# A change to a kernel

A Trainium2 kernel in raw Bass. Each change is traced through the code before it is run; then its result is given, and at the end why.

## The inputs

From the reference program:

~~~python
D_MODEL = 1024
BATCH = 1
SEQ = 1024
DEPTH = 1
D_MIX = D_MODEL
NSA_HEADS = 8
NSA_KV_HEADS = 2
NSA_HEAD_DIM = 64
NSA_WIDTH = NSA_HEADS * NSA_HEAD_DIM
NSA_KV_WIDTH = NSA_KV_HEADS * NSA_HEAD_DIM
CMP_LEN = 32
CMP_STRIDE = 16
CMP_HIDDEN = 2 * NSA_HEAD_DIM
SLC_BLOCK = 64
SLC_TOPN = 16
WINDOW = 512
Q_BLOCK = 128
HG_HEADS = 4
HG_KEY_DIM = 128
HG_VAL_DIM = 128
HG_WIDTH = HG_HEADS * HG_VAL_DIM
HG_CHUNK = 64
ROPE_THETA = 500000.0
ROT_DIM = NSA_HEAD_DIM // 4
D_FF = 4 * D_MODEL
EPS = 1e-6
NEG = -1e30
IN_SPLITS = (NSA_WIDTH, NSA_KV_WIDTH, NSA_KV_WIDTH, NSA_KV_WIDTH, NSA_KV_WIDTH,
             NSA_KV_WIDTH, NSA_KV_WIDTH, NSA_HEADS * 3,
             HG_HEADS * HG_KEY_DIM, HG_HEADS * HG_KEY_DIM, HG_WIDTH, HG_WIDTH)
D_IN = sum(IN_SPLITS)
kernel_name = 'hymba_nsa_hgrn2_block'
_drawn_inputs = setup_inputs
def setup_inputs(seed: int = 0) -> dict:
    key = jax.random.key(seed)
    ks = jax.random.split(key, 18)
    f32 = jnp.float32
    def w(k, shape, fan_in):
        return jax.random.normal(k, shape, f32) * fan_in ** -0.5
    def gain(k, shape):
        return 1.0 + 0.02 * jax.random.normal(k, shape, f32)
    L = DEPTH
    return {
        'x': jax.random.normal(ks[0], (BATCH, SEQ, D_MODEL), f32),
        'attn_norm': gain(ks[1], (L, D_MODEL)),
        'w_in': w(ks[2], (L, D_MODEL, D_IN), D_MODEL),
        'q_norm': gain(ks[3], (L, NSA_HEAD_DIM)),
        'k_norm': gain(ks[4], (L, NSA_HEAD_DIM)),
        'cmp_pe_k': 0.02 * jax.random.normal(ks[5], (L, CMP_LEN, NSA_HEAD_DIM), f32),
        'cmp_w1_k': w(ks[6], (L, CMP_LEN * NSA_HEAD_DIM, CMP_HIDDEN), CMP_LEN * NSA_HEAD_DIM),
        'cmp_w2_k': w(ks[7], (L, CMP_HIDDEN, NSA_HEAD_DIM), CMP_HIDDEN),
        'cmp_pe_v': 0.02 * jax.random.normal(ks[8], (L, CMP_LEN, NSA_HEAD_DIM), f32),
        'cmp_w1_v': w(ks[9], (L, CMP_LEN * NSA_HEAD_DIM, CMP_HIDDEN), CMP_LEN * NSA_HEAD_DIM),
        'cmp_w2_v': w(ks[10], (L, CMP_HIDDEN, NSA_HEAD_DIM), CMP_HIDDEN),
        'nsa_out_norm': gain(ks[11], (L, NSA_WIDTH)),
        'hgrn_lb': 0.5 * jax.random.normal(ks[12], (L + 1, HG_HEADS * HG_KEY_DIM), f32),
        'hgrn_out_norm': gain(ks[13], (L, HG_VAL_DIM)),
        'w_out': w(ks[14], (L, D_MIX, D_MODEL), D_MIX),
        'mlp_norm': gain(ks[15], (L, D_MODEL)),
        'w_mlp_in': w(ks[16], (L, D_MODEL, D_FF), D_MODEL),
        'w_mlp_out': w(ks[17], (L, D_FF, D_MODEL), D_FF),
    }
def setup_inputs(seed=0):
    import zlib
    import numpy as np
    out = dict(_drawn_inputs(seed))
    spreads = {}
    factors = {'attn_norm': 3.052,
     'q_norm': 7.249,
     'k_norm': 8.0,
     'cmp_pe_k': 47.903,
     'nsa_out_norm': 36.96,
     'hgrn_out_norm': 7.829,
     'mlp_norm': 11.148,
     'cmp_pe_v': 8.0}
    for name, (base, spread) in spreads.items():
        noise = np.random.default_rng([zlib.crc32(name.encode()), seed]).standard_normal(out[name].shape)
        drawn = base * np.exp(spread * noise) if base else spread * noise
        out[name] = __import__('jax').numpy.asarray(drawn.astype(out[name].dtype))
    for name, factor in factors.items():
        out[name] = (out[name] * factor).astype(out[name].dtype)
    return out
~~~

## The kernel

This version passes the check below. Parts that the changes do not touch are left out, as marked.

~~~python
import numpy as np
import concourse.bass as bass
from concourse import mybir
F32 = mybir.dt.float32
F32R = mybir.dt.float32r
BF16 = mybir.dt.bfloat16
I32 = mybir.dt.int32
ALU = mybir.AluOpType
ACT = mybir.ActivationFunctionType
AX = mybir.AxisListType.X
P = 128
S = 1024
D = 1024
NT = S // P
KC = D // P
NH, NG, DK = 8, 2, 64
HPG = NH // NG
CMP_LEN, CMP_STRIDE = 32, 16
NCMP = (S - CMP_LEN) // CMP_STRIDE + 1
NCP = NCMP + 1
CMP_STEPS = CMP_LEN // 2
WIN_T = 512 // P
HH = 4
FF = 4096
BW = 512
EPS = 1e-6
NEG = -1e30
Q0, KC0, VC0, KS0, VS0, KW0, VW0, GT0 = 0, 512, 640, 768, 896, 1024, 1152, 1280
NSAW = 1304
HQ0, HI0 = NSAW, NSAW + 1024
NHEADCOL = KW0 // DK + NG
TAIL = NSAW - 2 * BW
LEVELS = [64, 32, 16, 8, 4, 2, 1]
NF = FF // BW
def as_bf16(a):
    return np.ascontiguousarray((a.view(np.uint32) >> 16).astype(np.uint16))
def constants():
    pos = np.arange(S, dtype=np.float32)
    inv = (np.float32(500000.0) ** (-np.arange(0, 16, 2, dtype=np.float32) / np.float32(16))).astype(np.float32)
    ang = (pos[:, None] * inv[None, :]).astype(np.float32)
    rope = np.concatenate([np.cos(ang), np.sin(ang)], axis=1).astype(np.float32)
    i = np.arange(P)
    eye = np.eye(P, dtype=np.float32)
    masks = np.zeros((P, 3 * P), np.float32)
    masks[:, 0:P] = eye
    masks[:, P:2 * P] = np.where(i[None, :] <= i[:, None], 0.0, NEG)
    masks[:, 2 * P:] = np.where(i[None, :] > i[:, None], 0.0, NEG)
    t = (np.arange(NT)[:, None] * P + i[None, :])
    end = np.arange(NCP) * CMP_STRIDE + CMP_LEN - 1
    ok = (end[None, None, :] <= t[:, :, None]) & (np.arange(NCP) < NCMP)[None, None, :]
    cmask = np.where(ok, 0.0, NEG).transpose(1, 0, 2).reshape(P, NT * NCP).astype(np.float32)
    valid = (t >= CMP_LEN - 1).T.astype(np.float32)
    tree = np.zeros((P, (len(LEVELS) + 1) * P), np.int32)
    for n, b in enumerate(LEVELS):
        same = (i[:, None] // (2 * b)) == (i[None, :] // (2 * b))
        tree[:, n * P:(n + 1) * P] = same & (i[:, None] % (2 * b) < b) & (i[None, :] % (2 * b) >= b)
    tree[:, len(LEVELS) * P:] = np.eye(P)
    return {"c_rope": rope, "c_eye": eye, "c_masks": as_bf16(masks), "c_cmask": as_bf16(cmask),
            "c_valid": np.ascontiguousarray(valid), "c_tree": tree}
class Steps:
    def __init__(self, sem):
        self.sem, self.base, self.n = sem, 0, 0
    def mark(self, ins):
        self.n += 1
        return ins.then_inc(self.sem, 1)
    def now(self):
        return self.base + self.n
    def wait(self, eng):
        eng.wait_ge(self.sem, self.now())
    def enter(self, trip, per):
        self.start, self.per = self.base + self.n, per
        self.base, self.n = trip * per + self.start, 0
    def leave(self, trips):
        assert self.n == self.per, (self.n, self.per)
        self.base, self.n = self.start + trips * self.per, 0
# ... lines 76 to 115 left out
    def place(self):
        last = [-1] * S_BANKS
        self.banks, self.before = [], []
        for j, (kind, _, _, tiles) in enumerate(self.items):
            choices = [[b] for b in range(S_BANKS)] if len(tiles) <= 4 else [[b, b + 1] for b in range(S_BANKS - 1)]
            mine = min(choices, key=lambda c: (any(self.output_near(last[b], j) for b in c), max(last[b] for b in c)))
            self.banks.append(mine)
            self.before.append([last[b] for b in mine if last[b] >= 0])
            for b in mine:
                last[b] = j
    def output_near(self, u, j):
        near = u >= 0 and self.items[u][0] == "cmp" and j < u + AHEAD + 3
        return near
    def pair(self, j):
        hh, k = divmod(j, self.per_head)
        return NT * hh + (k - 1) // 2
    def pair_end(self, n):
        return (NT + 1) * (n // NT) + 2 + n % NT
    def _prep(self, hh):
        self.prep[hh] = [len(self.groups), len(self.groups) + 1]
        for half in range(2):
            self.groups.append(dict(item=None, hh=hh, half=half, n=4))
PREP_AT = 9
NEXT_AT = 27
FIRST = 10
PT_SLOTS = 10
P_SLOTS = 4
AHEAD = 3
S_BANKS = 4
T_BANK = 4
O_BANK = 6
D_SLOTS, E_SLOTS, X_SLOTS = 4, 3, 4
A_BANKS = (0, 1, 5, 6)
def program(nc, x, attn_norm, w_in, q_norm, k_norm, cmp_pe_k, cmp_w1_k, cmp_w2_k, cmp_pe_v, cmp_w1_v,
# ... lines 150 to 152 left out
    base = (nc.sbuf_base + 31) // 32 * 32
    def sb(name, shape, dt, offset=None):
        if offset is None:
            n = 2 if dt == BF16 else 4
            for k in shape[1:]:
                n *= k
            n = (n + 31) // 32 * 32
            offset = at["small"]
            at["small"] += n
        return nc.alloc_sbuf_tensor_at(name, list(shape), dt, offset=base + offset)
    HT_H = sb("hT_high", [P, KC, S], F32R, 0)
    HT_L = sb("hT_low", [P, KC, S], F32R, 32768)
    RING = 4
    w_raw = sb("w_raw", [P, RING, BW], F32, 65536)
    w_high = sb("w_high", [P, RING, BW], F32R, 73728)
    w_low = sb("w_low", [P, RING, BW], F32R, 81920)
    NSA_AT, FM_AT, HV_AT = 90112, 131840, 164608
# ... lines 170 to 182 left out
    KS_H = sb("k_high", [P, 2, NG, S], F32R, 0)
    KS_L = sb("k_low", [P, 2, NG, S], F32R, 16384)
    QT = sb("q_stack", [P, 2, S], F32R, 32768)
# ... lines 186 to 202 left out
    hst = sb("hgrn_state", [P, BW], F32, 53248)
    hDe = sb("hgrn_dend", [P, BW], F32, 55296)
    hEe = sb("hgrn_eend", [P, 2, BW], F32, 57344)
    hone = sb("hgrn_reset", [P, 2 * BW], F32, 61440)
    x1 = sb("x1", [P, NT, D], F32, FM_AT)
    row2 = sb("mixed_rows", [P, 2, D], F32, 197376)
    h1_H = sb("hidden_high", [P, 4, S], F32R, NSA_AT)
    h1_L = sb("hidden_low", [P, 4, S], F32R, NSA_AT + 16384)
    relu = sb("relu", [P, 4, BW], F32, HV_AT)
    relu2 = sb("relu_squared", [P, 4, BW], F32, HV_AT + 8192)
    junk2 = sb("squares2", [P, 2, D], F32, HV_AT + 16384)
    gain2 = sb("mlp_gain", [P, D], F32, HV_AT + 24576)
    rope = sb("rope", [P, NT, 16], F32)
    eye = sb("eye", [P, P], F32)
    qg = sb("q_gain", [P, DK], F32)
    kg = sb("k_gain", [P, DK], F32)
    gates = sb("gates", [P, NT, 24], F32)
# ... lines 220 to 236 left out
    ps = nc.alloc_psum_tensor("ps", [P, 8, BW], F32)
    ps_bf = None
    def sem(name):
        return nc.alloc_semaphore(name)
# ... lines 241 to 243 left out
    w_loaded = [sem(f"w_loaded{i}") for i in range(RING)]
    w_highs = sem("w_highs")
    w_split = sem("w_split")
    w_used = sem("w_used")
# ... lines 248 to 315 left out
    res_out = sem("residual_out")
    wo_full = sem("w_out_full")
    sum2_ready = sem("sum2_ready")
    m1_full = sem("hidden_full")
    m1_out = sem("hidden_out")
    sqd = sem("hidden_squared")
    h_high = sem("hidden_high_ready")
    h_low = sem("hidden_low_ready")
    m2_full = sem("mlp_out_full")
    out_sent = sem("out_sent")
    waits_passed = [sem("pool_waits_passed"), sem("dve_waits_passed")]
    NCONST = 12
    def stand_alone(eng):
        eng.sem_inc(waits_passed[eng is nc.vector])
    chunk_no = {"sp": 0, "pool": 0, "pe": 0}
    def load_chunk(eng, n, j, src, width=BW, first=False):
        if not first:
            eng.wait_ge(w_split, n + j - RING + 1)
        eng.dma_start(w_raw[:, j % RING, 0:width], src).then_inc(w_loaded[j % RING], 16)
    def split_chunk(eng, n, n4, j, width=BW, first=False):
        s = j % RING
        eng.wait_ge(w_loaded[s], (n4 + j // RING + 1) * 16)
        if not first:
            eng.wait_ge(w_used, n + j - RING + 1)
        stand_alone(eng)
        eng.tensor_copy(w_high[:, s, 0:width], w_raw[:, s, 0:width]).then_inc(w_highs, 1)
        eng.wait_ge(w_highs, n + j + 1)
        eng.tensor_tensor(w_low[:, s, 0:width], w_raw[:, s, 0:width],
                          w_high[:, s, 0:width].bitcast(F32), ALU.subtract).then_inc(w_split, 1)
    def three_passes(out_ap, a_hl, b_hl, first, last):
        ins = None
        for n, (i, j) in enumerate(((0, 0), (0, 1), (1, 0))):
            ins = nc.tensor.matmul(out_ap, a_hl[i], b_hl[j], start=first and n == 0, stop=last and n == 2)
        return ins
    def chunk_signals(ins, b, k, full):
        if b == 7:
            ins.then_inc(w_used, 1)
        elif k == KC - 1:
            ins.then_inc(full, 1)
    def rows_chunk(pe, n, j, width, full, bank_free=None):
        s, k = j % RING, j % KC
        pe.wait_ge(w_split, n + j + 1)
        for t in range(NT):
            if k == 0 and bank_free is not None:
                bank_free(t)
            a = [h[:, k, t * P:(t + 1) * P] for h in (HT_H, HT_L)]
            b = [w[:, s, 0:width] for w in (w_high, w_low)]
            chunk_signals(three_passes(ps[:, t, 0:width], a, b, k == 0, k == KC - 1), t, k, full)
    def cols_chunk(pe, n, j, full, bank_free=None):
        s, k = j % RING, j % KC
        pe.wait_ge(w_split, n + j + 1)
        for b in range(8):
            c, half = divmod(b, 2)
            if k == 0 and bank_free is not None:
                bank_free(b)
            a = [w[:, s, c * P:(c + 1) * P] for w in (w_high, w_low)]
            r = [h[:, k, half * BW:(half + 1) * BW] for h in (HT_H, HT_L)]
            chunk_signals(three_passes(ps[:, b, :], a, r, k == 0, k == KC - 1), b, k, full)
    def transpose_rows(pe, r, t, src):
        pe.wait_ge(rows_ready, NT * r + t + 1)
        for j in range(2):
            n = 2 * t + j
            if n >= 4:
                pe.wait_ge(rows_low, 16 * r + n - 3)
            for q in range(4):
                c = 4 * j + q
                ins = nc.tensor.transpose(ps[:, n % 4, q * P:(q + 1) * P], src[:, t % 2, c * P:(c + 1) * P], eye[:])
            ins.then_inc(rowsT_done, 1)
    def hT_slice(h, j, t):
        return h[:, 4 * j:4 * j + 4, t * P:(t + 1) * P]
    def bank4(b):
        return ps[:, b, :].rearrange("p (q c) -> p q c", q=4)
    def high_half(act, r, n, j, t):
        act.wait_ge(rowsT_done, 16 * r + n + 1)
        nc.scalar.activation(hT_slice(HT_H, j, t), bank4(n % 4), ACT.Copy).then_inc(rows_high, 1)
    def low_half(dve, r, n, j, t):
        dve.wait_ge(rows_high, 16 * r + n + 1)
        nc.vector.tensor_tensor(hT_slice(HT_L, j, t), bank4(n % 4), hT_slice(HT_H, j, t).bitcast(F32),
                                ALU.subtract).then_inc(rows_low, 1)
    def high_rows(act, r, t):
        for j in range(2):
            high_half(act, r, 2 * t + j, j, t)
    def low_rows(dve, r, t):
        for j in range(2):
            low_half(dve, r, 2 * t + j, j, t)
# ... lines 401 to 404 left out
    def cols_of(a, b):
        return [x[:, a:b] for x in norm_bufs]
    def table_for(act, func):
        act.activation(unused[:], eps[:], func)
    def root_act(act, bufs, width):
        sums, _, log, root = bufs
        n = roots["act"] = roots["act"] + 1
        act.activation(log, sums, ACT.Ln, bias=eps[:, 0:1], scale=1.0 / width).then_inc(logs_ready, 1)
        act.wait_ge(logs_ready, n)
        act.activation(root, log, ACT.Exp, scale=-0.5).then_inc(root_ready, 1)
# ... lines 415 to 429 left out
    CW = NCMP + 2
    hid_all = [ps[:, 5 + kv, 0:NG * CW].rearrange("p (g n) -> p g n", g=NG) for kv in range(2)]
    hid_ps = [h[:, :, 0:NCMP] for h in hid_all]
    def pair_tokens(eng_copy, kv, b):
        for g in range(NG):
            for a in range(2):
                eng_copy(pairs[a * DK:(a + 1) * DK, kv, g, b * BW // 2:(b + 1) * BW // 2],
                         ps[g * DK:(g + 1) * DK, 1 + 2 * kv + b, a:BW:2]).then_inc(tok_pairs[b], 1)
    it = Items()
    def key_stack(tensor, m):
        return tensor[:, m // 4, (m // 2) % 2, (m % 2) * BW:(m % 2 + 1) * BW]
    def stack_half(pe, m, slot, half):
        for q in range(4):
            ins = nc.tensor.transpose(ps[:, T_BANK + m % 2, q * P:(q + 1) * P],
                                      stage[:, slot, 4 * half + q, :, :].rearrange("p a d -> p (a d)"), eye[:])
        ins.then_inc(t_full, 1)
    def scores_view(j):
        w = len(it.items[j][3]) * P
        b = it.banks[j]
        return ps[:, b[0], 0:w] if w <= BW else ps[:, b[0]:b[0] + 2, 0:w // 2]
    def pt_free(eng, m, ib):
        n = it.groups[m]["ptn"] - PT_SLOTS
        if n >= 0:
            old = [u for u in it.groups if u.get("ptn") == n][0]
            eng.wait_ge(pv_done, ib + (old["item"] + 1))
    def tree_halves(ap, b):
        v = ap.rearrange("p (n c) -> p n c", c=2 * b)
        return v[:, :, 0:b], v[:, :, b:2 * b]
    def per_head(ap):
        return ap.rearrange("p (h t) -> p h t", h=HH)
    ngain = nsa[:, 0, KC0:KC0 + BW]
    hgain = nsa[:, 0, KW0:KW0 + P]
    junk_mix = [nsa[:, 5 + i, KC0:KC0 + BW] for i in range(2)]
    w_in0 = w_in[0]
    blocks = [(2 * BW, TAIL), (0, BW), (BW, BW), (HQ0, BW), (HQ0 + BW, BW), (HI0, BW), (HI0 + BW, BW)]
    W_OUT_AT = 8 * len(blocks)
    MLP_AT = W_OUT_AT + 16
    with nc.Block() as block:
        @block.sync
        def _(sp):
            for t in range(NT):
                sp.dma_start(x_in[:, t, :], x[0, t * P:(t + 1) * P, :]).then_inc(x_loaded[t], 16)
            for j in range(KC):
                load_chunk(sp, 0, j, w_in0[j * P:(j + 1) * P, 2 * BW:NSAW], TAIL, first=j < RING)
            for pair, col0 in enumerate((0, HQ0, HI0)):
                if pair == 2:
                    sp.wait_ge(prep_done, 1)
                    for kv, w in enumerate((cmp_w1_k, cmp_w1_v)):
                        sp.dma_start(w1[:, kv, :, :], w[0].rearrange("(s p) h -> p s h", p=P)).then_inc(c2_loaded, 16)
                with sp.Fori(0, 2) as i:
                    n = (i + (1 + 2 * pair)) * KC
                    for j in range(KC):
                        load_chunk(sp, n, j, w_in0[j * P:(j + 1) * P, bass.ds(i * BW + col0, BW)])
            sp.wait_ge(w_used, 8 * len(blocks))
            sp.dma_start(masks[:], c_masks.bitcast(BF16)).then_inc(m_loaded, 16)
            sp.dma_start(cmask[:], c_cmask.bitcast(BF16)).then_inc(m_loaded, 16)
            sp.wait_ge(o_free, 72)
            sp.dma_start(tree[:, :, :].rearrange("p n t -> p (n t)"), c_tree).then_inc(t_loaded, 16)
            sp.dma_start(ngain, nsa_out_norm[0].partition_broadcast(P)).then_inc(g_loaded, 16)
            sp.dma_start(hgain, hgrn_out_norm[0].partition_broadcast(P)).then_inc(g_loaded, 16)
            for blk in range(2):
                for k in range(KC):
                    if blk == 0 and k == RING:
                        sp.wait_ge(st_ready, NT + 1)
                        for t in range(NT):
                            sp.dma_start(x1[:, t, :], x[0, t * P:(t + 1) * P, :]).then_inc(x2_loaded, 16)
                    load_chunk(sp, W_OUT_AT, blk * KC + k, w_out[0, k * P:(k + 1) * P, blk * BW:(blk + 1) * BW])
            sp.wait_ge(rows_ready, 2 * NT)
            sp.dma_start(gain2[:], mlp_norm[0].partition_broadcast(P)).then_inc(g2_loaded, 16)
            with sp.Fori(0, NF) as i:
                for j in range(KC):
                    load_chunk(sp, i * 16 + MLP_AT, j, w_mlp_in[0, j * P:(j + 1) * P, bass.ds(i * BW, BW)])
                for j in range(KC):
                    half, fc = divmod(j, 4)
                    load_chunk(sp, i * 16 + MLP_AT, KC + j,
                               w_mlp_out[0, bass.ds(i * BW + fc * P, P), half * BW:(half + 1) * BW])
            for t in range(NT):
                sp.wait_ge(res_out, 16 * (NF + 1) - NT + t + 1)
                sp.dma_start(out[0, t * P:(t + 1) * P, :], x1[:, t, :]).then_inc(out_sent, 16)
            sp.wait_ge(out_sent, 16 * NT)
        @block.gpsimd
        def _(pool):
            pool.memset(eps[:], EPS).then_inc(pool_set, 1)
            pool.memset(vc[:], 0.0).then_inc(pool_set, 1)
# ... lines 514 to 520 left out
            def stage_head(n, slot, src):
                pool.tensor_copy(stage[:, slot, :, :, :], src.unsqueeze(2).to_broadcast([P, NT, 2, DK])).then_inc(stage_ready, 1)
# ... lines 523 to 541 left out
            for n in range(4):
                f2 = fm[:, 1, 2 * n:2 * n + 2, :, :].rearrange("p c h t -> p (c h t)")
                pool.tensor_scalar(hk[:, 2 * n:2 * n + 2, :].rearrange("p c x -> p (c x)"), f2, -1.0, 1.0,
                                   ALU.mult, ALU.add).then_inc(k_done, 1)
            pool.wait_ge(bc_done, 4)
            with pool.Fori(0, NT) as c:
# ... lines 548 to 563 left out
                pool.wait_ge(eb_ready, c + 1)
                stand_alone(pool)
                pool.tensor_tensor(hQe[:], fm[:, 0, bass.ds(c, 1), :, :].rearrange("p a h t -> p (a h t)"), hEe[:, 0, :],
                                   ALU.mult).then_inc(qe_ready, 1)
            for j in range(16):
                split_chunk(pool, W_OUT_AT, W_OUT_AT // RING, j)
            with pool.Fori(0, NF) as i:
                for j in range(16):
                    split_chunk(pool, i * 16 + MLP_AT, i * 4 + MLP_AT // RING, j)
        @block.scalar
        def _(act):
            for dst, src in ((rope[:, :, :], c_rope.rearrange("(t p) c -> p t c", p=P)), (eye[:], c_eye),
                             (valid[:], c_valid),
                             (gain_row[:], attn_norm[0].partition_broadcast(P)),
                             (qg[:], q_norm[0].partition_broadcast(P)), (kg[:], k_norm[0].partition_broadcast(P)),
# ... lines 579 to 595 left out
            for t in range(4, NT):
                high_rows(act, 0, t)
            def evacuate(b, blk, dst, func=ACT.Copy):
                if b < 7:
                    act.wait_ge(proj_full, blk * 7 + b + 1)
                else:
                    act.wait_ge(w_used, (blk + 1) * KC)
                act.activation(dst, ps[:, b, 0:dst.shape[-1]] if len(dst.shape) == 2 else
                               ps[:, b, :].rearrange("p (c t) -> p c t", t=P), func).then_inc(proj_out, 1)
# ... lines 605 to 609 left out
            for t in range(NT):
                if t >= 2:
                    act.wait_ge(sq_summed, t - 1)
                else:
                    act.wait_ge(proj_out, 24)
                act.activation(sq[:, t % 2, :], nsa[:, t, 0:NHEADCOL * DK], ACT.Square).then_inc(sq_ready, 1)
            act.activation(gates[:, :, :], nsa[:, :, GT0:NSAW], ACT.Sigmoid).then_inc(gates_done, 1)
            act.wait_ge(sq_summed, NT)
# ... lines 618 to 623 left out
            pe_rows = ps[:, 0, 0:2 * CMP_STEPS].rearrange("p (k s) -> p k s", k=2).unsqueeze(2).to_broadcast([P, 2, NG, CMP_STEPS])
            act.activation(pairs[:, :, :, S // 2:], pe_rows, ACT.Copy).then_inc(smallT_out, 1)
            act.activation(lb[:, 0:2, :].rearrange("p a h -> p (a h)"), ps[:, 0, 64:64 + 2 * HH], ACT.Copy).then_inc(smallT_out, 1)
            act.wait_ge(hid_step, 3)
            act.activation(lb[:, 2:4, :], lb[:, 2:4, :], ACT.Exp).then_inc(lb_exp, 1)
# ... lines 629 to 631 left out
            for kv in range(2):
                act.wait_ge(hid_full, kv + 1)
                act.activation(cbias[:, kv:kv + 1], hid_all[kv][:, 0, CW - 1:CW], ACT.Copy).then_inc(cb_ready, 1)
                act.wait_ge(cb_ready, kv + 1)
                if kv:
# ... lines 637 to 639 left out
                if kv == 0:
                    act.activation(kc[:, :, :].rearrange("p g n -> p (g n)"), ps[:, 0, 0:P], ACT.Copy).then_inc(cmp_out, 1)
            act.wait_ge(pool_set, 2)
            for a in range(2):
                act.activation(vc[a * DK:(a + 1) * DK, a, :, :].rearrange("p g d -> p (g d)"),
                               ps[a * DK:(a + 1) * DK, 7, 0:P], ACT.Copy).then_inc(cmp_out, 1)
            for i, func in enumerate((ACT.Copy, ACT.Silu)):
                for t in range(NT):
# ... lines 648 to 654 left out
            def att_act(g, pr):
                i = g * 2 + pr
                tb, ab, ib = i * len(it.groups) + FIRST, i * it.n_act + FIRST, i * len(it.items)
                def prep(hh):
                    for half, m in enumerate(it.prep[hh]):
                        act.wait_ge(t_full, tb + (m + 1))
                        act.activation(QT[:, hh, half * BW:(half + 1) * BW], ps[:, T_BANK + m % 2, :], ACT.Copy).then_inc(t_act, 1)
                def exponentials(j):
# ... lines 663 to 675 left out
                    act.activation(o, sv, ACT.Exp, bias=negmax[:, j:j + 1],
                                   accum_out=rsums[:, hh, t, int(kind == "win"):int(kind == "win") + 1]).then_inc(exp_done, 1)
                table_for(act, ACT.Exp)
                exponentials(0)
                exponentials(1)
                for j in range(len(it.items)):
                    if j in (PREP_AT, NEXT_AT):
                        prep(int(j == PREP_AT))
                    for m in it.of[j]:
                        if it.groups[m]["act"]:
                            act.wait_ge(t_full, tb + (m + 1))
                            pt_free(act, m, ib)
                            n = it.groups[m]["n"] * P
                            act.activation(pT[:, it.groups[m]["pt"], 0:n], ps[:, T_BANK + m % 2, 0:n], ACT.Copy).then_inc(t_act, 1)
                    if j + 2 < len(it.items):
                        exponentials(j + 2)
# ... lines 692 to 698 left out
            for t in range(NT):
                if t >= 2:
                    act.wait_ge(ysum_ready, t - 1)
                act.activation(junk_mix[t % 2], nsa[:, t, 0:BW], ACT.Square, accum_out=ssq[:, t:t + 1]).then_inc(ysum_ready, 1)
            act.wait_ge(ysum_ready, NT)
            root_act(act, cols_of(0, NT), BW)
            with act.Fori(0, NT) as c:
# ... lines 706 to 713 left out
                act.wait_ge(st_ready, c + 1)
                act.activation(hK0[:], hk[:, bass.ds(c, 1), :].rearrange("p a x -> p (a x)"), ACT.Copy).then_inc(k0_ready, 1)
                act.wait_ge(de_ready, c + 1)
                act.activation(hEe[:, 1, :], hDe[:], ACT.Exp).then_inc(ee_ready, 1)
                act.activation(hEe[:, 0, :], bc, ACT.Exp).then_inc(eb_ready, 1)
                act.wait_ge(KT_full, c + 1)
                act.activation(hKT[:], ps[:, 3, :], ACT.Copy).then_inc(KT_ready, 1)
                act.wait_ge(st_full, c + 1)
                act.activation(hv[:, 0, bass.ds(c, 1), :].rearrange("p a x -> p (a x)"), ps[:, 2, :], ACT.Copy)\
# ... lines 723 to 739 left out
            for half in range(2):
                for t in range(NT):
                    n = NT * half + t
                    act.wait_ge(res_out, n + 1)
                    if n >= 2:
                        act.wait_ge(sum2_ready, n - 1)
                    act.activation(junk2[:, t % 2, 0:BW], x1[:, t, half * BW:(half + 1) * BW], ACT.Square,
                                   accum_out=ssq2[:, half, t:t + 1]).then_inc(sum2_ready, 1)
            act.wait_ge(sums_ready, NT + 1)
            root_act(act, cols_of(48, 48 + NT), D)
            for t in range(NT):
                high_rows(act, 2, t)
            with act.Fori(0, NF) as i:
                def high(b):
                    act.wait_ge(sqd, i * 8 + (b + 1))
                    c, half = divmod(b, 2)
                    act.activation(h1_H[:, c, half * BW:(half + 1) * BW], relu2[:, b % 4, :], ACT.Copy).then_inc(h_high, 1)
                for b in range(8):
                    if b < 7:
                        act.wait_ge(m1_full, i * 7 + (b + 1))
                    else:
                        act.wait_ge(w_used, i * 16 + (MLP_AT + KC))
                    act.activation(relu[:, b % 4, :], ps[:, b, :], ACT.Relu).then_inc(m1_out, 1)
                    if b:
                        high(b - 1)
                high(7)
        @block.vector
        def _(dve):
            dve.wait_ge(c_loaded, 16 * NCONST)
            def rows(t):
                if t >= 2:
                    dve.wait_ge(rowsT_done, 2 * (t - 1))
                dve.scalar_tensor_tensor(row[:, t % 2, :], x_in[:, t, :], rstd[:, t:t + 1], gain_row[:],
                                         ALU.mult, ALU.mult).then_inc(rows_ready, 1)
# ... lines 774 to 780 left out
            for t in range(NT):
                dve.wait_ge(sq_ready, t + 1)
                dve.tensor_reduce(hsum[:, t, 0:NHEADCOL],
                                  sq[:, t % 2, :].rearrange("p (h d) -> p h d", d=DK), AX, ALU.add).then_inc(sq_summed, 1)
            st = Steps(prep_step)
            st.mark(dve.tensor_scalar(qg[:], qg[:], DK ** -0.5, None, ALU.mult))
# ... lines 787 to 863 left out
                def prep(hh):
                    for half, m in enumerate(it.prep[hh]):
                        dve.wait_ge(t_act, ab + it.groups[m]["act_after"])
                        q = QT[DK:P, hh, half * BW:(half + 1) * BW]
                        dve.tensor_tensor(q, ps[DK:P, T_BANK + m % 2, :], q.bitcast(F32), ALU.subtract).then_inc(t_dve, 1)
# ... lines 869 to 954 left out
            with dve.Fori(0, NT) as c:
# ... lines 956 to 959 left out
                def merge(u):
                    dve.wait_ge(A_full, c * 8 + (u + 1))
                    if u:
                        dve.wait_ge(A_merged, c * 8 + u)
                    stand_alone(dve)
                    dve.copy_predicated(per_head(hA[:]), tree[:, u, :].unsqueeze(1).to_broadcast([P, HH, P]),
                                        per_head(ps[:, A_BANKS[u % len(A_BANKS)], :])).then_inc(A_merged, 1)
# ... lines 967 to 983 left out
                for h in range(HH):
                    cols = slice(h * P, (h + 1) * P)
                    ins = dve.scalar_tensor_tensor(hst[:, cols], hst[:, cols], hEe[:, 0, (h + 1) * P - 1:(h + 1) * P],
                                                   ps[:, 4, cols], ALU.mult, ALU.add)
                    ins.then_inc(st_ready, 1) if h == HH - 1 else sst.mark(ins)
            sst.leave(NT)
            mx.leave(NT)
# ... lines 991 to 1000 left out
            for t in range(NT):
                low_half(dve, 1, NT + t, 1, t)
            def add_banks(full, count, used, half):
                for t in range(NT):
                    if t < 7:
                        dve.wait_ge(full, count + (t + 1))
                    else:
                        dve.wait_ge(w_used, used)
                    xs = x1[:, t, half * BW:(half + 1) * BW]
                    dve.tensor_tensor(xs, ps[:, t, :], xs, ALU.add).then_inc(res_out, 1)
            dve.wait_ge(x2_loaded, 16 * NT)
            for half in range(2):
                add_banks(wo_full, 7 * half, W_OUT_AT + KC * (half + 1), half)
            dve.wait_ge(g2_loaded, 16)
            dve.wait_ge(sum2_ready, 2 * NT)
            dve.tensor_tensor(ssq[:, 48:48 + NT], ssq2[:, 0, :], ssq2[:, 1, :], ALU.add).then_inc(sums_ready, 1)
            root_dve(dve, cols_of(48, 48 + NT), D)
            for t in range(NT):
# ... lines 1019 to 1021 left out
                    dve.wait_ge(rowsT_done, 32 + 2 * (t - 1))
                dve.scalar_tensor_tensor(row2[:, t % 2, :], x1[:, t, :], rstd[:, 48 + t:49 + t], gain2[:],
                                         ALU.mult, ALU.mult).then_inc(rows_ready, 1)
                if t:
                    low_rows(dve, 2, t - 1)
            low_rows(dve, 2, NT - 1)
            with dve.Fori(0, NF) as i:
                def low(b):
                    dve.wait_ge(h_high, i * 8 + (b + 1))
                    c, half = divmod(b, 2)
                    cols = slice(half * BW, (half + 1) * BW)
                    dve.tensor_tensor(h1_L[:, c, cols], relu2[:, b % 4, :], h1_H[:, c, cols].bitcast(F32), ALU.subtract)\
                        .then_inc(h_low, 1)
                for b in range(8):
                    dve.wait_ge(m1_out, i * 8 + (b + 1))
                    dve.tensor_tensor(relu2[:, b % 4, :], relu[:, b % 4, :], relu[:, b % 4, :], ALU.mult).then_inc(sqd, 1)
                    if b:
                        low(b - 1)
                low(7)
                for half in range(2):
                    add_banks(m2_full, i * 14 + 7 * half, i * 16 + (MLP_AT + KC + 4 * (half + 1)), half)
        @block.tensor
        def _(pe):
            pe.wait_ge(c_loaded, 16 * NCONST)
            for t in range(NT):
                transpose_rows(pe, 0, t, row)
            def compress_pe(pe):
# ... lines 1049 to 1069 left out
                for kv in range(2):
                    pe.wait_ge(hid_ready, kv + 1)
                    h2 = hid2.rearrange("p (g a n) -> p g a n", g=NG, a=2)
                    if kv == 0:
                        nc.tensor.matmul(ps[:, 0, 0:P].rearrange("p (g n) -> p g n", g=NG), w2[:, 0, :, :].rearrange("p a d -> p (a d)"),
                                         h2[:, :, 0, :], start=True, stop=True).then_inc(cmp_full, 1)
                    else:
                        for g in range(NG):
# ... lines 1078 to 1084 left out
            def freed(blk):
                return lambda b: pe.wait_ge(proj_out, (blk - 1) * 8 + (b + 1))
            for pair in range(3):
                if pair == 2:
# ... lines 1089 to 1112 left out
                def bank_free(m):
                    if m < 2:
                        pe.wait_ge(t_act, ab)
                        pe.wait_ge(t_dve, vb)
                        return
                    u = it.groups[m - 2]
                    if u["act"]:
                        pe.wait_ge(t_act, ab + u["act_after"])
                    if u["dve"]:
                        pe.wait_ge(t_dve, vb + u["dve_after"])
                def prep(hh):
                    pe.wait_ge(stage_ready, i * 2 + (7 - hh))
                    for half, m in enumerate(it.prep[hh]):
                        bank_free(m)
                        stack_half(pe, m, hh, half)
# ... lines 1128 to 1165 left out
                def transposes(j):
                    pe.wait_ge(exp_done, ib + (j + 1))
                    for m in it.of[j]:
                        bank_free(m)
                        u = it.groups[m]
                        for q in range(u["n"]):
                            ins = nc.tensor.transpose(ps[:, T_BANK + m % 2, q * P:(q + 1) * P],
                                                      probs[:, j % P_SLOTS, (u["first"] + q) * P:(u["first"] + q + 1) * P], eye[:])
                        ins.then_inc(t_full, 1)
# ... lines 1175 to 1213 left out
            with pe.Fori(0, NT) as c:
                def product(u, lhs, rhs):
                    for h in range(HH):
                        ins = nc.tensor.matmul(ps[:, A_BANKS[u % len(A_BANKS)], h * P:(h + 1) * P], lhs(h), rhs(h),
                                               start=True, stop=True)
                    ins.then_inc(A_full, 1)
# ... lines 1220 to 1259 left out
            for j in range(16):
                rows_chunk(pe, W_OUT_AT, j, BW, wo_full,
                           (lambda b: pe.wait_ge(res_out, b + 1)) if j >= KC else None)
            pe.wait_ge(res_out, 16)
            for t in range(NT):
                transpose_rows(pe, 2, t, row2)
            pe.wait_ge(rows_low, 48)
            with pe.Fori(0, NF) as i:
                n = i * 16 + MLP_AT
                for j in range(KC):
                    cols_chunk(pe, n, j, m1_full, lambda b: pe.wait_ge(res_out, i * 16 + (8 + b + 1)))
                for j in range(KC):
                    half, fc = divmod(j, 4)
                    s_ = (KC + j) % RING
                    pe.wait_ge(w_split, n + (KC + j + 1))
                    if half == 0:
                        pe.wait_ge(h_low, i * 8 + (2 * fc + 2))
                    for t in range(NT):
                        if fc == 0:
                            if half == 0:
                                pe.wait_ge(m1_out, i * 8 + (t + 1))
                            else:
                                pe.wait_ge(res_out, i * 16 + (16 + t + 1))
                        a = [h[:, fc, t * P:(t + 1) * P] for h in (h1_H, h1_L)]
                        r = [w[:, s_, :] for w in (w_high, w_low)]
                        ins = three_passes(ps[:, t, :], a, r, fc == 0, fc == 3)
                        if t == 7:
                            ins.then_inc(w_used, 1)
                        elif fc == 3:
                            ins.then_inc(m2_full, 1)
_INS = ["x", "attn_norm", "w_in", "q_norm", "k_norm", "cmp_pe_k", "cmp_w1_k", "cmp_w2_k", "cmp_pe_v", "cmp_w1_v",
        "cmp_w2_v", "nsa_out_norm", "hgrn_lb", "hgrn_out_norm", "w_out", "mlp_norm", "w_mlp_in", "w_mlp_out"]
def kernel(**inputs):
    import numpy as _np
    import concourse.bacc as _bacc
    from concourse import mybir as _mybir
    from concourse.bass_utils import run_bass_kernel_spmd as _run
    nc = _bacc.Bacc("TRN2", target_bir_lowering=False, num_devices=1)
    arrays, args = {}, []
    data = {name: _np.ascontiguousarray(inputs[name]) for name in _INS}
    data.update(constants())
    for name, a in data.items():
        arrays[f"in_{name}_dram"] = a
        args.append(nc.dram_tensor(f"in_{name}_dram", a.shape, _mybir.dt.from_np(a.dtype), kind="ExternalInput").ap())
    out = nc.dram_tensor("out_0_dram", (1, S, D), _mybir.dt.float32, kind="ExternalOutput").ap()
    program(nc, *args, out)
    r = _run(nc, [arrays], core_ids=[0])
    return r.results[0]["out_0_dram"]
~~~

## The check

Each version is built for the chip and then run in the instruction-level simulator with its race detector on. The run must end, and the outputs must be finite and agree with the reference within bounds. A version can fail by a data race, a semaphore race, a deadlock, NaN or inf, wrong values, a read of memory that it has not written, or a refusal by the build. The simulator fills memory that was never written with NaN and refuses most reads of bytes that still belong to an earlier tile. The race detector takes semaphore waits and drains, with what follows from them, as order. Queue order serves between TensorE's matmuls and transposes, except in the row-tile case below; on another engine it does not order a compute instruction's write after an earlier compute instruction's read, whatever the distance. It also counts as data races, when nothing orders them, two engines on one PSUM bank and 32-partition quadrant, reads included; two matmuls from different row tiles of one tiling mode into one bank and quadrant; and two Pool instructions in which different Q7 cores both read or both write the same 16 partitions, the cores being counted from each operand's start partition. A wait on an engine's compute instruction covers its earlier compute instructions. Most reads of SBUF or PSUM bytes last written under another tensor's name are refused, padding included.

## Change 1, to the kernel above

~~~diff
--- before.py
+++ after.py
@@ -31,7 +31,8 @@
 NHEADCOL = KW0 // DK + NG
 TAIL = NSAW - 2 * BW
 LEVELS = [64, 32, 16, 8, 4, 2, 1]
-NF = FF // BW
+FB = 256
+NFB = FF // FB
 def as_bf16(a):
     return np.ascontiguousarray((a.view(np.uint32) >> 16).astype(np.uint16))
 def constants():
@@ -206,11 +207,13 @@
     hone = sb("hgrn_reset", [P, 2 * BW], F32, 61440)
     x1 = sb("x1", [P, NT, D], F32, FM_AT)
     row2 = sb("mixed_rows", [P, 2, D], F32, 197376)
-    h1_H = sb("hidden_high", [P, 4, S], F32R, NSA_AT)
-    h1_L = sb("hidden_low", [P, 4, S], F32R, NSA_AT + 16384)
+    h1_H = sb("hidden_high", [P, 2, 2, S], F32R, NSA_AT)
+    h1_L = sb("hidden_low", [P, 2, 2, S], F32R, NSA_AT + 16384)
+    w2_high = sb("w2_high", [P, RING, BW], F32R, NSA_AT + 32768)
+    w2_low = sb("w2_low", [P, RING, BW], F32R, HV_AT + 16384)
     relu = sb("relu", [P, 4, BW], F32, HV_AT)
     relu2 = sb("relu_squared", [P, 4, BW], F32, HV_AT + 8192)
-    junk2 = sb("squares2", [P, 2, D], F32, HV_AT + 16384)
+    junk2 = sb("squares2", [P, 2, D], F32, HV_AT)
     gain2 = sb("mlp_gain", [P, D], F32, HV_AT + 24576)
     rope = sb("rope", [P, NT, 16], F32)
     eye = sb("eye", [P, P], F32)
@@ -464,6 +467,12 @@
     blocks = [(2 * BW, TAIL), (0, BW), (BW, BW), (HQ0, BW), (HQ0 + BW, BW), (HI0, BW), (HI0 + BW, BW)]
     W_OUT_AT = 8 * len(blocks)
     MLP_AT = W_OUT_AT + 16
+    def hidden_chunk(i):
+        return MLP_AT + (8 * i - 4 if not isinstance(i, int) or i else 0)
+    def mlp_out_chunk(i):
+        return MLP_AT + 8 + 8 * i
+    def added(i):
+        return 16 + 16 * i
     with nc.Block() as block:
         @block.sync
         def _(sp):
@@ -496,15 +505,27 @@
                     load_chunk(sp, W_OUT_AT, blk * KC + k, w_out[0, k * P:(k + 1) * P, blk * BW:(blk + 1) * BW])
             sp.wait_ge(rows_ready, 2 * NT)
             sp.dma_start(gain2[:], mlp_norm[0].partition_broadcast(P)).then_inc(g2_loaded, 16)
-            with sp.Fori(0, NF) as i:
-                for j in range(KC):
-                    load_chunk(sp, i * 16 + MLP_AT, j, w_mlp_in[0, j * P:(j + 1) * P, bass.ds(i * BW, BW)])
-                for j in range(KC):
-                    half, fc = divmod(j, 4)
-                    load_chunk(sp, i * 16 + MLP_AT, KC + j,
-                               w_mlp_out[0, bass.ds(i * BW + fc * P, P), half * BW:(half + 1) * BW])
+            def load_hidden(i):
+                n = hidden_chunk(i)
+                for j in range(RING):
+                    sp.wait_ge(w_split, n + (j - RING + 1))
+                    sp.dma_start(w_raw[:, j, :].rearrange("p (a c) -> p a c", a=2),
+                                 w_mlp_in[0, 2 * j * P:2 * (j + 1) * P, bass.ds(i * FB, FB)]
+                                 .rearrange("(a p) c -> p a c", p=P)).then_inc(w_loaded[j], 16)
+            def load_mlp_out(i):
+                n = mlp_out_chunk(i)
+                for j in range(RING):
+                    half, fc = divmod(j, 2)
+                    sp.wait_ge(w_split, n + (j - RING + 1))
+                    sp.dma_start(w_raw[:, j, :], w_mlp_out[0, bass.ds(i * FB + fc * P, P), half * BW:(half + 1) * BW])\
+                        .then_inc(w_loaded[j], 16)
+            load_hidden(0)
+            with sp.Fori(0, NFB - 1) as i:
+                load_hidden(i + 1)
+                load_mlp_out(i)
+            load_mlp_out(NFB - 1)
             for t in range(NT):
-                sp.wait_ge(res_out, 16 * (NF + 1) - NT + t + 1)
+                sp.wait_ge(res_out, added(NFB) - NT + t + 1)
                 sp.dma_start(out[0, t * P:(t + 1) * P, :], x1[:, t, :]).then_inc(out_sent, 16)
             sp.wait_ge(out_sent, 16 * NT)
         @block.gpsimd
@@ -567,9 +588,29 @@
                                    ALU.mult).then_inc(qe_ready, 1)
             for j in range(16):
                 split_chunk(pool, W_OUT_AT, W_OUT_AT // RING, j)
-            with pool.Fori(0, NF) as i:
-                for j in range(16):
-                    split_chunk(pool, i * 16 + MLP_AT, i * 4 + MLP_AT // RING, j)
+            def split_to(high, low, n, n4, j, used):
+                pool.wait_ge(w_loaded[j], (n4 + 1) * 16)
+                if used is not None:
+                    pool.wait_ge(w_used, used + (j + 1))
+                stand_alone(pool)
+                pool.tensor_copy(high[:, j, :], w_raw[:, j, :]).then_inc(w_highs, 1)
+                pool.wait_ge(w_highs, n + (j + 1))
+                pool.tensor_tensor(low[:, j, :], w_raw[:, j, :], high[:, j, :].bitcast(F32), ALU.subtract)\
+                    .then_inc(w_split, 1)
+            M4 = MLP_AT // RING
+            for j in range(RING):
+                split_to(w_high, w_low, hidden_chunk(0), M4, j, MLP_AT - RING)
+            for j in range(RING):
+                split_to(w_high, w_low, hidden_chunk(1), M4 + 1, j, hidden_chunk(0))
+            for j in range(RING):
+                split_to(w2_high, w2_low, mlp_out_chunk(0), M4 + 2, j, None)
+            with pool.Fori(1, NFB - 1) as i:
+                for j in range(RING):
+                    split_to(w_high, w_low, hidden_chunk(i + 1), i * 2 + (M4 + 1), j, hidden_chunk(i))
+                for j in range(RING):
+                    split_to(w2_high, w2_low, mlp_out_chunk(i), i * 2 + (M4 + 2), j, mlp_out_chunk(i - 1))
+            for j in range(RING):
+                split_to(w2_high, w2_low, MLP_AT + 4 + 8 * (NFB - 1), M4 + 2 * NFB - 1, j, mlp_out_chunk(NFB - 2))
         @block.scalar
         def _(act):
             for dst, src in ((rope[:, :, :], c_rope.rearrange("(t p) c -> p t c", p=P)), (eye[:], c_eye),
@@ -749,20 +790,28 @@
             root_act(act, cols_of(48, 48 + NT), D)
             for t in range(NT):
                 high_rows(act, 2, t)
-            with act.Fori(0, NF) as i:
-                def high(b):
-                    act.wait_ge(sqd, i * 8 + (b + 1))
-                    c, half = divmod(b, 2)
-                    act.activation(h1_H[:, c, half * BW:(half + 1) * BW], relu2[:, b % 4, :], ACT.Copy).then_inc(h_high, 1)
-                for b in range(8):
-                    if b < 7:
-                        act.wait_ge(m1_full, i * 7 + (b + 1))
+            def hidden_act(i, par, c):
+                for half in range(2):
+                    b = 2 * c + half
+                    if b < 3:
+                        act.wait_ge(m1_full, i * 3 + (b + 1))
                     else:
-                        act.wait_ge(w_used, i * 16 + (MLP_AT + KC))
-                    act.activation(relu[:, b % 4, :], ps[:, b, :], ACT.Relu).then_inc(m1_out, 1)
-                    if b:
-                        high(b - 1)
-                high(7)
+                        act.wait_ge(w_used, hidden_chunk(i) + RING)
+                    if not isinstance(i, int):
+                        act.wait_ge(sqd, i * 4 + (b - 3))
+                    act.activation(relu[:, b, :], ps[:, b, :], ACT.Relu).then_inc(m1_out, 1)
+                for half in range(2):
+                    b = 2 * c + half
+                    act.wait_ge(m1_out, i * 4 + (b + 1))
+                    act.activation(h1_H[:, par, c, half * BW:(half + 1) * BW], relu[:, b, :], ACT.Square).then_inc(h_high, 1)
+            for c in range(2):
+                hidden_act(0, 0, c)
+            with act.Fori(0, NFB // 2 - 1) as r:
+                for par in range(2):
+                    for c in range(2):
+                        hidden_act(r * 2 + (par + 1), 1 - par, c)
+            for c in range(2):
+                hidden_act(NFB - 1, 1, c)
         @block.vector
         def _(dve):
             dve.wait_ge(c_loaded, 16 * NCONST)
@@ -1025,21 +1074,41 @@
                 if t:
                     low_rows(dve, 2, t - 1)
             low_rows(dve, 2, NT - 1)
-            with dve.Fori(0, NF) as i:
-                def low(b):
-                    dve.wait_ge(h_high, i * 8 + (b + 1))
-                    c, half = divmod(b, 2)
+            def hidden_dve(i, par, c):
+                for half in range(2):
+                    b = 2 * c + half
+                    dve.wait_ge(m1_out, i * 4 + (b + 1))
+                    dve.tensor_tensor(relu2[:, b, :], relu[:, b, :], relu[:, b, :], ALU.mult).then_inc(sqd, 1)
+                for half in range(2):
+                    b = 2 * c + half
                     cols = slice(half * BW, (half + 1) * BW)
-                    dve.tensor_tensor(h1_L[:, c, cols], relu2[:, b % 4, :], h1_H[:, c, cols].bitcast(F32), ALU.subtract)\
+                    dve.wait_ge(sqd, i * 4 + (b + 1))
+                    dve.wait_ge(h_high, i * 4 + (b + 1))
+                    dve.tensor_tensor(h1_L[:, par, c, cols], relu2[:, b, :], h1_H[:, par, c, cols].bitcast(F32), ALU.subtract)\
                         .then_inc(h_low, 1)
-                for b in range(8):
-                    dve.wait_ge(m1_out, i * 8 + (b + 1))
-                    dve.tensor_tensor(relu2[:, b % 4, :], relu[:, b % 4, :], relu[:, b % 4, :], ALU.mult).then_inc(sqd, 1)
-                    if b:
-                        low(b - 1)
-                low(7)
-                for half in range(2):
-                    add_banks(m2_full, i * 14 + 7 * half, i * 16 + (MLP_AT + KC + 4 * (half + 1)), half)
+            def add_group(i, g, last=False):
+                half, tg = divmod(g, 2)
+                for tt in range(4):
+                    if tg == 0 or tt < 3:
+                        dve.wait_ge(m2_full, i * 14 + (7 * half + 4 * tg + tt + 1))
+                    else:
+                        dve.wait_ge(w_used, mlp_out_chunk(i) - (RING if last else 0) + (2 * half + 2))
+                    xs = x1[:, 4 * tg + tt, half * BW:(half + 1) * BW]
+                    dve.tensor_tensor(xs, ps[:, (0 if g == 2 else 4) + tt, :], xs, ALU.add).then_inc(res_out, 1)
+            def block_dve(i, par):
+                hidden_dve(i + 1, 1 - par, 0)
+                add_group(i, 0)
+                hidden_dve(i + 1, 1 - par, 1)
+                for g in range(1, 4):
+                    add_group(i, g)
+            for c in range(2):
+                hidden_dve(0, 0, c)
+            with dve.Fori(0, NFB // 2 - 1) as r:
+                for par in range(2):
+                    block_dve(r * 2 + par, par)
+            block_dve(NFB - 2, 0)
+            for g in range(4):
+                add_group(NFB - 1, g, True)
         @block.tensor
         def _(pe):
             pe.wait_ge(c_loaded, 16 * NCONST)
@@ -1264,29 +1333,66 @@
             for t in range(NT):
                 transpose_rows(pe, 2, t, row2)
             pe.wait_ge(rows_low, 48)
-            with pe.Fori(0, NF) as i:
-                n = i * 16 + MLP_AT
-                for j in range(KC):
-                    cols_chunk(pe, n, j, m1_full, lambda b: pe.wait_ge(res_out, i * 16 + (8 + b + 1)))
-                for j in range(KC):
-                    half, fc = divmod(j, 4)
-                    s_ = (KC + j) % RING
-                    pe.wait_ge(w_split, n + (KC + j + 1))
-                    if half == 0:
-                        pe.wait_ge(h_low, i * 8 + (2 * fc + 2))
-                    for t in range(NT):
-                        if fc == 0:
-                            if half == 0:
-                                pe.wait_ge(m1_out, i * 8 + (t + 1))
-                            else:
-                                pe.wait_ge(res_out, i * 16 + (16 + t + 1))
-                        a = [h[:, fc, t * P:(t + 1) * P] for h in (h1_H, h1_L)]
-                        r = [w[:, s_, :] for w in (w_high, w_low)]
-                        ins = three_passes(ps[:, t, :], a, r, fc == 0, fc == 3)
-                        if t == 7:
+            def hidden_pe(i, c):
+                for j in range(RING):
+                    pe.wait_ge(w_split, hidden_chunk(i) + (j + 1))
+                    for a in range(2):
+                        k = 2 * j + a
+                        lhs = [w[:, j, a * FB + c * P:a * FB + (c + 1) * P] for w in (w_high, w_low)]
+                        for half in range(2):
+                            r_ = [h[:, k, half * BW:(half + 1) * BW] for h in (HT_H, HT_L)]
+                            ins = three_passes(ps[:, 2 * c + half, :], lhs, r_, k == 0, k == KC - 1)
+                            if c == 1 and a == 1 and half == 1:
+                                ins.then_inc(w_used, 1)
+                            elif k == KC - 1:
+                                ins.then_inc(m1_full, 1)
+            def group_pe(i, par, g, last=False):
+                half, tg = divmod(g, 2)
+                n = mlp_out_chunk(i) - (RING if last else 0)
+                for fc in range(2):
+                    j = 2 * half + fc
+                    pe.wait_ge(w_split, n + (j + 1))
+                    pe.wait_ge(h_low, i * 4 + (2 * fc + tg + 1))
+                    rhs = [w[:, j, :] for w in (w2_high, w2_low)]
+                    for tt in range(4):
+                        t = 4 * tg + tt
+                        lhs = [h[:, par, fc, t * P:(t + 1) * P] for h in (h1_H, h1_L)]
+                        ins = three_passes(ps[:, (0 if g == 2 else 4) + tt, :], lhs, rhs, fc == 0, fc == 1)
+                        if tg == 1 and tt == 3:
                             ins.then_inc(w_used, 1)
-                        elif fc == 3:
+                        elif fc == 1:
                             ins.then_inc(m2_full, 1)
+            def block_pe(i, par, first=False, last=False):
+                if not last:
+                    if first:
+                        pe.wait_ge(m1_out, 2)
+                    else:
+                        pe.wait_ge(res_out, added(i) - 4)
+                    hidden_pe(i + 1, 0)
+                pe.wait_ge(res_out, added(i))
+                group_pe(i, par, 0, last)
+                if not last:
+                    if first:
+                        pe.wait_ge(m1_out, 4)
+                    hidden_pe(i + 1, 1)
+                pe.wait_ge(res_out, added(i) + 4)
+                group_pe(i, par, 1, last)
+                if last:
+                    pe.wait_ge(res_out, added(i) - 4)
+                else:
+                    pe.wait_ge(m1_out, i * 4 + 8)
+                group_pe(i, par, 2, last)
+                pe.wait_ge(res_out, added(i) + 8)
+                group_pe(i, par, 3, last)
+            for c in range(2):
+                hidden_pe(0, c)
+            for i in range(2):
+                block_pe(i, i, first=i == 0)
+            with pe.Fori(1, NFB // 2 - 1) as r:
+                for par in range(2):
+                    block_pe(r * 2 + par, par)
+            block_pe(NFB - 2, 0)
+            block_pe(NFB - 1, 1, last=True)
 _INS = ["x", "attn_norm", "w_in", "q_norm", "k_norm", "cmp_pe_k", "cmp_w1_k", "cmp_w2_k", "cmp_pe_v", "cmp_w1_v",
         "cmp_w2_v", "nsa_out_norm", "hgrn_lb", "hgrn_out_norm", "w_out", "mlp_norm", "w_mlp_in", "w_mlp_out"]
 def kernel(**inputs):
~~~

### Trace

1. Hunks in order.
- Constants: `NF` becomes `FB = 256`, `NFB = 16`.
- Buffers: `h1_H`/`h1_L` reshaped to [P,2,2,S]; new `w2_high` (NSA_AT+32768) and `w2_low` (HV_AT+16384); `junk2` moves to HV_AT.
- Index helpers: `hidden_chunk`, `mlp_out_chunk`, `added`.
- SP: `load_hidden`, `load_mlp_out`, using `w_raw`, `w_split`, `w_loaded`; final `res_out` wait.
- Pool: `split_to`, peeled; `w_used`, `w_highs`, `w_split`.
- ACT: `hidden_act`, using banks 0-3, `relu`, `h1_H`, `m1_out`, `h_high`, `sqd`.
- DVE: `hidden_dve`, `add_group`, `block_dve`.
- PE: `hidden_pe`, `group_pe`, `block_pe`; banks 0-7, `w_used`, `m1_full`, `m2_full`.

2. Space. The old `h1_H`/`h1_L` took 4·1024·4 = 16384 bytes a partition, and 2·2·1024·4 is the same. `w2_high` takes 8192 bytes, 122880 to 131072, below FM_AT = 131840 where `x1` starts. `w2_low` takes HV_AT+16384 to HV_AT+24576, where `gain2` begins. `junk2` covers HV_AT to +8192, exactly `relu`; ACT writes both, and ACT reaches `relu` only after `m1_full`, which PE gives after `rows_low` 48, itself downstream of the squares. No overlap remains live.

3. Do earlier users of those bytes finish first? `split_to(w2_high, ...)` with `used=None` follows the hidden(1) splits, which wait `w_used >= MLP_AT + j + 1`. PE raises that inside `hidden_pe(0, ...)`, after `pe.wait_ge(res_out, 16)` and `rows_low` 48. The mixing work on ACT and DVE precedes those increments. This closes for the printed users of `nsa` and `hv`.

4. Chunk numbering, with MLP_AT = 56+16 = 72. Pool splits in the order h0 (72..75), h1 (76..79), o0 (80..83), h2 (84..87), o1 (88..91), and so on. `hidden_chunk(1)` = 76, `mlp_out_chunk(0)` = 80, `hidden_chunk(2)` = 84, `mlp_out_chunk(1)` = 88: all agree. In the Pool loop at i=1, `i * 2 + (M4 + 1)` = M4+3 for h2, the fourth round of each slot. At i=14, h15 is 72+116 = 188 and o14 is 72+8+112 = 192. The next split therefore starts at 196 = MLP_AT+124, as Pool's last loop says: `MLP_AT + 4 + 8 * (NFB - 1)`.

5. The helper for the last output chunk gives `mlp_out_chunk(15)` = 72+8+120 = 200, four more than 196, because no hidden chunk follows h15. PE and DVE subtract this with `n = mlp_out_chunk(i) - (RING if last else 0)`. Pool uses its own constant. Does SP correct it too?

6. SP's lines: `n = mlp_out_chunk(i)`, then `sp.wait_ge(w_split, n + (j - RING + 1))`, with no correction, and the tail call is `load_mlp_out(NFB - 1)`.
- Trip 0: o0 at j=0 waits 80-3 = 77, meaning h1's slot 0 (index 76) has been split. That is the right release of `w_raw[:, 0]`.
- Middle trip i=7: n = 136, wait 133, meaning h8's slot 0 (index 132) split. Right.
- Trip 14: n = 192, wait 189, meaning h15's index 188 split. Right.
- Tail: n = 200, j=0, wait 197.

Freeing slot 0 from o14 (index 192) would need only 193; the wait asks for 197.

7. Can `w_split` reach 197 without that load? Splits before Pool's last loop are 72 + 4+4+4 + 14·8 = 196. The 197th increment is the subtract of the last loop at j=0. It follows `pool.wait_ge(w_loaded[j], (n4 + 1) * 16)` with n4 = M4+31, so `w_loaded[0]` must reach (M4+32)·16. SP's MLP loads on slot 0 before the tail are 1 + 15·2 = 31, giving (M4+31)·16. The 32nd load is the DMA standing behind SP's wait for 197. SP waits for Pool's split, and Pool waits for SP's load. Nothing else increments `w_split` or `w_loaded`.

8. Does the rest stay clean up to that point? PSUM: hidden uses banks 0-3, groups 0, 1 and 3 use 4-7, and group 2 uses 0-3. `hidden_pe(i + 1, 0)` waits `added(i) - 4`, block i-1's group-2 add. Group 0 waits `added(i)`, group 1 +4, group 3 +8. Group 2 waits `m1_out` i·4+8, all four evacuations of hidden i+1. PE and its readers are separated.

9. Counts: `m1_full` gets 2 from c=0 and 1 from c=1, so 3 per block; `m2_full` gets 4+3+4+3 = 14; `w_used` gets 4 per hidden and 4 per output. The waits use the same strides.

10. `relu2[:, b]` rewritten by DVE after its own earlier read: is that ordered? `hidden_dve(0, 0, 1)` has `dve.wait_ge(sqd, i * 4 + (b + 1))` for 3 and 4, increments made after the c=0 subtracts. A wait covers earlier instructions, so b=0 and 1 are safe; c=1 is covered by the next block's `sqd` waits 5 and 6. `relu` on ACT is covered likewise by its `m1_out` waits.

11. The final `hidden_act(NFB - 1, 1, c)` passes an int, so the `sqd` wait vanishes. Does DVE still read `relu` of block 14? PE's hidden(15) waits `res_out >= added(14) - 4`, incremented after both `hidden_dve(14, ...)` calls in `block_dve(13)`. Closed by that wait.

12. Parity: `h1_H` at parity 1-par is rewritten for hidden i+1 only after `m1_full` of i+1, issued by PE after block i-1's groups, and PE matmuls complete in program order as the Trainium skill states on TensorE. Closed.

13. Weighing: steps 8 to 12 show no race ahead of the tail. Steps 6 and 7 give a circular wait that no schedule avoids: SP needs `w_split` 197, Pool can reach only 196 until SP loads. PE's `group_pe(15, ...)`, DVE's last adds and the output DMAs all stall behind it. The forecast is a hang at the final output-weight load.

Verdict before the run: it deadlocks (chance of passing: 2 in 100).

### Result

The version deadlocked.

~~~text
DeadlockException: Deadlock detected!
simulate(): machine quiescent with 17 timeline(s) still parked — deadlock:
  core 0 I-1290: parked on SemWait { wait: SyncWait { sync_type: semaphore, id: 110, ant_name: Some("w_loaded0"), wait_mode: sem_ge_imm, wait_value: Some(800), wait_reg: None }, receive_overhead_ns: 8 }
  core 0 I-4104: parked on SemWait { wait: SyncWait { sync_type: semaphore, id: 194, ant_name: Some("mlp_out_full"), wait_mode: sem_ge_imm, wait_value: Some(211), wait_reg: None }, receive_overhead_ns: 7 }
  core 0 I-516: parked on SemWait { wait: SyncWait { sync_type: semaphore, id: 115, ant_name: Some("w_split"), wait_mode: sem_ge_imm, wait_value: Some(197), wait_reg: None }, receive_overhead_ns: 0 }
[cut]
~~~

## Trying a fix

Steps 5 to 7 found it: `w_split` parked at 197 is SP's tail wait, `w_loaded0` at 800, (18 + 32)·16, is Pool's, and `mlp_out_full` at 211 is DVE's for block 15. SP alone needs the RING correction.

~~~diff
--- before.py
+++ after.py
@@ -513,6 +513,6 @@
                                  w_mlp_in[0, 2 * j * P:2 * (j + 1) * P, bass.ds(i * FB, FB)]
                                  .rearrange("(a p) c -> p a c", p=P)).then_inc(w_loaded[j], 16)
-            def load_mlp_out(i):
-                n = mlp_out_chunk(i)
+            def load_mlp_out(i, last=False):
+                n = mlp_out_chunk(i) - (RING if last else 0)
                 for j in range(RING):
                     half, fc = divmod(j, 2)
@@ -524,5 +524,5 @@
                 load_hidden(i + 1)
                 load_mlp_out(i)
-            load_mlp_out(NFB - 1)
+            load_mlp_out(NFB - 1, True)
             for t in range(NT):
                 sp.wait_ge(res_out, added(NFB) - NT + t + 1)
~~~

The tail loads now wait for `w_split` 193 to 196, the splits of block 14's output chunks in the same slots, so Pool can reach them and no raw slot is overwritten early. Pool, PE and DVE already number the last chunks from 196. The park at 211 shows that the blocks before the tail ran. What remains is a race or a bound in the last adds, where the printed counts close. Chance of passing: 92 in 100.

The patched version passed the check.

The run ended with correct values and no race reported, so the tail wait was the only fault that the check met; the patched version was not run on a chip. The patch cures the fault: SP's tail loads still wait for the splits that free their slots. It gives up nothing of the change. `mlp_out_chunk` could hold the correction instead, if PE and DVE then dropped their own `RING` subtraction.

## Why change 1 failed

The rule is that a wait must not ask for an increment that needs work standing behind that same wait; it follows from semaphore counting and program order on SP and Pool. Before the change, every MLP block loaded 16 chunks in one order, so one formula served the last block too. By those waits a chip would hang too (not run); the Trainium skill's page on debugging hangs lists unsatisfiable semaphore waits as a cause.

The trace in hindsight. Steps 6 and 7 decided it, and the run of the patched version bears them out. Steps 2 and 3 judged the reuse of the old attention and HGRN bytes from printed users only, some being left out; the patched version, same there, raised no objection in the simulator. Steps 8 to 12 found no race, and the patched version agrees under the simulator. Step 13's stall of DVE's last adds shows in the message. The trace named no second fault, and none appeared.

To carry over. When a software pipeline is peeled and its last block drops a chunk, recompute the running chunk index on every engine that uses it, the loading queue included, and compare each tail wait with the increments possible before it.
